# A change to a kernel

A Trainium2 kernel in Tile. Each change is traced through the code before it is run; then its result is given, and at the end why.

## The inputs

From the reference program:

~~~python
D_MODEL = 1024
BATCH = 1
SEQ = 256
DEPTH = 2
CHUNK = 64
D_MIX = D_MODEL
GM_WIDTH = D_MIX // 2
GM_HEADS = 8
GM_HEAD_DIM = GM_WIDTH // GM_HEADS
GM_BLOCK = 128
SB_WIDTH = D_MIX - GM_WIDTH
SB_HEADS = 8
SB_HEAD_DIM = SB_WIDTH // SB_HEADS
SB_BLOCK = 128
IN_COLS = 2 * GM_WIDTH + 3 * SB_WIDTH
PEER_HEADS = 8
PEER_QUERY_DIM = 256
PEER_HALF = PEER_QUERY_DIM // 2
N_KEYS = 128
N_EXPERTS = N_KEYS * N_KEYS
PEER_TOPK = 16
PEER_BLOCK = 128
ADA_SCALE = 0.5
EPS = 1e-6
RMS_EPS = 1e-6
SSD_WIDTH = D_MODEL
SSD_HEAD_DIM = 64
SSD_HEADS = SSD_WIDTH // SSD_HEAD_DIM
SSD_GROUPS = 2
SSD_HEADS_PER_GROUP = SSD_HEADS // SSD_GROUPS
SSD_STATE = 64
SSD_CONV = 4
SSD_CHUNK = 128
SSD_CONV_DIM = SSD_WIDTH + 2 * SSD_GROUPS * SSD_STATE
GLA_HEADS = 8
GLA_VALUE_WIDTH = D_MODEL
GLA_KEY_WIDTH = D_MODEL // 2
GLA_HEAD_K = GLA_KEY_WIDTH // GLA_HEADS
GLA_HEAD_V = GLA_VALUE_WIDTH // GLA_HEADS
GLA_GATE_RANK = 16
GLA_GATE_NORMALIZER = 16.0
GLA_CHUNK = 64
MOBA_HEADS = 16
def setup_inputs(seed=0):
    out = dict(first_inputs(seed))
    for name, value in second_inputs(seed + 1).items():
        if name != "x":
            out[name + "_2"] = value
    return out
def setup_inputs(seed=0):
    import zlib
    import numpy as np
    out = dict(_drawn_inputs(seed))
    spreads = {}
    factors = {'gm_vnorm': 3.579,
     'even_conv_b_2': 4.148,
     'even_ssd_norm_2': 4.938,
     'even_gate_b_2': 3.888,
     'even_gla_norm_2': 7.871,
     'odd_norm_2': 8.0,
     'final_norm_2': 2.736}
    for name, (base, spread) in spreads.items():
        noise = np.random.default_rng([zlib.crc32(name.encode()), seed]).standard_normal(out[name].shape)
        drawn = base * np.exp(spread * noise) if base else spread * noise
        out[name] = jnp.asarray(drawn.astype(out[name].dtype))
    for name, factor in factors.items():
        out[name] = (out[name] * factor).astype(out[name].dtype)
    return out
~~~

## The kernel

This version passes the check below. Parts that the changes do not touch are left out, as marked.

~~~python
from contextlib import ExitStack, nullcontext
import concourse.bass as bass
import concourse.tile as tile
from concourse import mybir
from concourse._compat import with_exitstack
from concourse.masks import make_identity
F32 = mybir.dt.float32
F32R = mybir.dt.float32r
BF16 = mybir.dt.bfloat16
F16 = mybir.dt.float16
I32 = mybir.dt.int32
U32 = mybir.dt.uint32
# ... lines 13 to 17 left out
S = 256
# ... lines 19 to 40 left out
def kernel_body(ctx: ExitStack, tc: tile.TileContext, x, cols, ada_w, w_in, gm_wt, gm_vnorm, w_out,
# ... lines 42 to 44 left out
    ve, se, pe, gp, sy = nc.vector, nc.scalar, nc.tensor, nc.gpsimd, nc.sync
    cst = ctx.enter_context(tc.tile_pool(name="cst", bufs=1))
    strm = ctx.enter_context(tc.tile_pool(name="strm", bufs=3))
# ... lines 48 to 72 left out
    sy.dma_start(col, cols)
    for t in range(T):
        sy.dma_start(X[:, t, :], x[t * 128:t * 128 + 128, :])
# ... lines 76 to 119 left out
        else:
            ve.tensor_tensor_reduce(junk, src, src, 1.0, 0.0, ALU.mult, ALU.add, dst)
    def split(raw, n, pool=None, tags=("hi", "lo"), bufs=None):
        pool = pool or strm
        kw = dict(bufs=bufs) if bufs else {}
        return split_to(pool.tile([128, n], F32R, name="hi", tag=tags[0], **kw),
                        pool.tile([128, n], F32R, name="lo", tag=tags[1], **kw), raw)
    def split_to(hi, lo, raw):
        se.activation(hi, raw, AF.Copy)
        tt(lo, raw, hi.bitcast(F32), ALU.subtract)
        return hi, lo
    def load(ap, shape=(128, 1024)):
        raw = strm.tile([128, 1024], F32, name="raw", tag="raw", bufs=3)
        v = raw
        if len(shape) == 3:
            v = raw.rearrange("p (a b) -> p a b", a=shape[1])
        sy.dma_start(v, ap)
        return raw
    def ht_tiles(pool=None, name="hT", nk=K8):
        pool = pool or htp
        return (pool.tile([128, nk, S], F32R, name=name + "_hi", tag=name + "_hi"),
                pool.tile([128, nk, S], F32R, name=name + "_lo", tag=name + "_lo"))
    def transposed(rows, gain, hl, k0=0, n=K8, name="tp"):
        hi, lo = hl
        for kk in range(n // 2):
            ps = bank(name)
            for j in range(2):
                k = 2 * kk + j
                for t in range(T):
                    pe.transpose(ps[:, j * S + t * 128:j * S + t * 128 + 128], rows[t][:, k * 128:k * 128 + 128], ident)
            if gain is None:
                d = slice(k0 + 2 * kk, k0 + 2 * kk + 2)
                se.activation(hi[:, d].rearrange("p a b -> p (a b)"), ps, AF.Copy)
                tt(lo[:, d].rearrange("p a b -> p (a b)"), ps, hi[:, d].rearrange("p a b -> p (a b)").bitcast(F32), ALU.subtract)
                continue
            for j in range(2):
                k = 2 * kk + j
                se.activation(hi[:, k0 + k, :], ps[:, j * S:j * S + S], AF.Copy, scale=gain[:, k:k + 1])
            for j in range(2):
                k = 2 * kk + j
                ve.scalar_tensor_tensor(lo[:, k0 + k, :], ps[:, j * S:j * S + S], gain[:, k:k + 1],
                                        hi[:, k0 + k, :].bitcast(F32), ALU.mult, ALU.subtract)
        return hl
    sums = cst.tile([128, T, 2, 8], F32, name="sums")
    parts = [[None, 0, None] for _ in range(T)]
    def x_sumsq(t, src, junk, q=0, mult=1.0 / D, eps=EPS):
        prev, n, cell = parts[t]
        if cell is not None:
            p = sml.tile([128, 1], F32, name="part", tag="ss")
            ts(p, cell[0], cell[1], prev, ALU.mult, ALU.add)
            prev = p
        dst = sums[:, t, q, n:n + 1]
        se.activation(junk, src, AF.Square, accum_out=dst)
        parts[t] = [eps if prev is None else prev, n + 1, (dst, mult)]
    def x_rstd(t, make=rsqrt):
        prev, _, (cell, mult) = parts[t]
        parts[t] = [None, 0, None]
        return make(cell, 1, mult, prev)
    def scaled(src, r):
        xn = strm.tile([128, D], F32, name="xn", tag="raw", bufs=3)
        for hf in range(2):
            c = slice(hf * 512, hf * 512 + 512)
            ts(xn[:, c], src[:, c], r, None, ALU.mult)
        return xn
    def turned(xn, at):
        for k in range(K8):
            pe.transpose(at(k), xn[:, k * 128:k * 128 + 128], ident)
    def mm_cols(dst, hT, w, c0, k, first, last):
        (hh, hl), (wh, wl) = hT, w
        pe.matmul(dst, lhsT=wh[:, c0:c0 + 128], rhs=hh[:, k, :], start=first, stop=False, skip_group_check=True)
        pe.matmul(dst, lhsT=wh[:, c0:c0 + 128], rhs=hl[:, k, :], start=False, stop=False, skip_group_check=True)
        pe.matmul(dst, lhsT=wl[:, c0:c0 + 128], rhs=hh[:, k, :], start=False, stop=last, skip_group_check=True)
    def mm_rows(dsts, hT, w, t, k, first, last, n=512):
        (hh, hl), (wh, wl) = hT, w
        a, b = hh[:, k, t * 128:t * 128 + 128], hl[:, k, t * 128:t * 128 + 128]
        mk = dict(skip_group_check=True)
        for g, d in enumerate(dsts):
            pe.matmul(d, lhsT=a, rhs=wh[:, g * n:g * n + n], start=first, stop=False, **mk)
            pe.matmul(d, lhsT=a, rhs=wl[:, g * n:g * n + n], start=False, stop=False, **mk)
        for g, d in enumerate(dsts):
# ... lines 200 to 211 stand in the diff
            else:
                raw = load(src)
            if k == 0:
                st[g] = acc(g)
                ts(st[g], raw, cact[:, 0:1], None, ALU.mult)
                return
            for c in [slice(0, 512), slice(512, 1024)] if halved else [slice(0, 1024)]:
                ve.scalar_tensor_tensor(st[g][:, c], raw[:, c], cact[:, k:k + 1], st[g][:, c], ALU.mult, ALU.add)
        def fin(g):
            ps = bank("ta" if g in late_groups else name)
            for j in range(8):
                pe.matmul(ps[:, j:j + 1], lhsT=st[g][:, j * 128:j * 128 + 128], rhs=ones, start=True, stop=True)
            store = lambda: tt(MOD[l][:, g * 8:g * 8 + 8], ps[:, 0:8], C("ada_b", l * 48 + g * 8, 8), ALU.add)
            if g in late_groups:
                return store
            store()
        for g in groups:
            for k in range(8):
                tasks.append(lambda g=g, k=k: part(g, k))
            (late if g in late_groups else tasks).append(lambda g=g: fin(g))
        return tasks
    def bcast_rows(dst, colv, scale=1.0):
        for hf in range(2):
            ps = bank("bc")
            for j in range(4):
                k = hf * 4 + j
                pe.matmul(ps[:, j * 128:j * 128 + 128], lhsT=colv[:, k:k + 1].to_broadcast([128, 128]), rhs=ident,
                          start=True, stop=True)
            ts(dst[:, hf * 512:hf * 512 + 512], ps, scale, None, ALU.mult)
    def gain1(l, g, norm, name):
        a = sml.tile([128, 8], F32, name=name, tag="gain1")
        ve.scalar_tensor_tensor(a, MOD[l][:, g * 8:g * 8 + 8], 1.0, C(norm, l * 8, 8), ALU.add, ALU.mult)
        return a
    def add_gated(acc, G, t, c, scr):
        n = c.stop - c.start
        tmp = scr.tile([128, 512], F32, name="gt", tag="gt", bufs=2)[:, :n]
        tt(tmp, acc, G[:, c], ALU.mult)
        tt(X[:, t, c], X[:, t, c], tmp, ALU.add)
        x_sumsq(t, X[:, t, c], tmp)
    bgq = []
    def fill(n=1):
        for _ in range(min(n, len(bgq))):
            with tc.issue_after(cur["free"].ins) if len(bgq) <= 2 and "free" in cur else nullcontext():
                bgq.pop(0)()
    def out_proj(acc, yT, w, k0, k1):
        for k in range(k0, k1):
            fill()
            hl = split(load(w[k * 128:k * 128 + 128, :]), 1024)
            for t in range(T):
                mm_rows([acc[t, 0], acc[t, 1]], yT, hl, t, k % 8, k == 0, False)
    def finish(held, epilogue, then, mid=()):
        E = mybir.EngineType
        with tc.manual_schedule(engines={E.PE, E.DVE, E.Activation}):
            n = len(held)
            half = [slice(0, 512), slice(512, 1024)]
            def products(t, hf, a, b):
                for i in range(a, b):
                    held[i](t, half[hf], i == n - 1)
            for hf in range(2):
                products(0, hf, 0, n)
                epilogue(0, half[hf])
            xn0 = then.rows(0)
            products(1, 0, 0, n)
            epilogue(1, half[0])
            products(1, 1, 0, max(0, n - 2))
            then.prepare(0)
            then.turn(xn0, 0)
            then.hi(0)
            products(1, 1, max(0, n - 2), n)
            epilogue(1, half[1])
            then.lo(0, 0)
            xn1 = then.rows(1)
            then.early(0)
            for f in [f() for f in mid]:
                f()
            then.prepare(1)
            then.lo(0, 1)
            then.turn(xn1, 1)
            then.hi(1)
            then.early(1)
# ... lines 292 to 294 left out
    class Norm:
# ... lines 296 to 307 left out
        def turn(self, xn, t):
            if t == 0:
                self.banks = [bank("tp") for _ in range(2 if self.apart else 4)]
            elif self.apart:
# ... lines 312 to 326 left out
        def lo(self, t, q):
# ... lines 328 to 334 left out
            for i in range(0, len(p), n):
                w = self.scr.tile([128, 512], F32, name="hfull", tag="hfull", bufs=1)
                for j, (k, src, c) in enumerate(p[i:i + n]):
# ... lines 338 to 367 left out
    class NextBlock(Norm):
        def __init__(self, scr, gain, lead):
            super().__init__(scr, gain, None, False, lead)
            self.w = scr.tile([128, D], F32, name="fn")
            sy.dma_start(self.w, row("final_norm").to_broadcast([128, D]))
# ... lines 373 to 418 left out
    def proj_cols(hT, src, lead=0):
# ... lines 420 to 423 left out
        for k in range(K8):
# ... lines 425 to 433 left out
            if k == lead - 1:
                for i, wh in enumerate(ws):
# ... lines 436 to 438 left out
    class Lead:
        def __init__(self, hT, ws, name, nb):
            self.hT, self.ws, self.name, self.nb, self.acc = hT, ws, name, nb, {}
        def parts(self, t):
            if t not in self.acc:
                self.acc[t] = [bank(self.name) for _ in range(self.nb)]
            return [(k, wh, wl, g, d) for k, wh, wl in self.ws for g, d in enumerate(self.acc[t])]
# ... lines 446 to 457 left out
    def lead_rows(src, n=3):
        ws = [(k,) + whole(src)(k) for k in range(n)]
        return lambda hT: Lead(hT, ws, "pw", 2)
    def lead_half(src, n=3):
# ... lines 462 to 481 left out
    def mixer(l, hT, then):
        with ExitStack() as es:
            scr = es.enter_context(tc.tile_pool(name=f"mx{l}", bufs=1))
            late = []
            if l == 0:
                ring = [scr.tile([128, 1024], F32, name=f"ada_raw{i}") for i in range(2)]
                ada_acc = lambda g: scr.tile([128, 1024], F32, name="ada_acc", tag="ada_acc", bufs=2)
                more = [scr.tile([128, n, 1024], F32, name="more", tag=tag) for n, tag in ((3, "aT"), (2, "Y"))]
                first_norm(scr, hT, ada_acc, ring + [m[:, i, :] for m in more for i in range(m.shape[1])])
                bgq.extend(ada_tasks(0, (2, 4, 3), ada_acc, ring, late=late, late_groups=(4, 3), halved=True))
# ... lines 492 to 511 left out
            sy.dma_start(wt, gm_wt[l])
            ve.memset(wt[64:128, :, 0:64], 0.0)
            sy.dma_start(vgn, gm_vnorm[l:l + 1, :].to_broadcast([128, 512]))
# ... lines 515 to 602 left out
            nxt = then(scr)
            ahead(whole(peer_wq[l, :, 0:1024]))
            finish(held, lambda t, c: add_gated(within(acc, t, c), G, t, c, scr), nxt, late)
    def first_norm(scr, hT, acc, ring):
# ... lines 607 to 609 left out
        tasks = ada_tasks(0, (1, 0), acc, ring, "ta")
        src = paired(w_in[0, :, 512:1024])
        with tc.manual_schedule(engines={E.PE, E.DVE, E.Activation}):
            tasks[0]()
            for t in range(T):
                x_sumsq(t, X[:, t, :], strm.tile([128, 1024], F32, name="junk", tag="raw", bufs=3))
            r = rsqrt(sums[:, :, 0, 0], T, 1.0 / D)
            for t in range(T):
                parts[t] = [None, 0, None]
                xn = strm.tile([128, D], F32, name="xn", tag="raw", bufs=3)
# ... lines 620 to 641 left out
    def peer(l, hT, then):
        with ExitStack() as es:
            scr = es.enter_context(tc.tile_pool(name=f"pr{l}", bufs=1))
            NY = 60
            Y = scr.tile([128, NY, S], F32, name="Wy", tag="Wy")
            W = scr.tile([128, 128 - NY, S], F32, name="Wx")
            row = lambda b: Y[:, b, :] if b < NY else W[:, b - NY, :]
            SC = [W[:, 52 + 8 * t:60 + 8 * t, :].rearrange("p a (b c) -> p (a b) c", c=128) for t in range(T)]
            qT = W[:, 36:52, :]
# ... lines 651 to 654 left out
            KT = W[:, 35, :].rearrange("p (a b) -> p a b", a=2)
            sy.dma_start(KT, peer_kt[l])
# ... lines 657 to 661 left out
            tk = Scr(W, 20)
            st = {}
# ... lines 664 to 682 left out
            def t_alloc(t):
                st[t] = dict(v=tk.tile([128, 16, 16], F32, name=f"v16{t}"), i=tk.tile([128, 16, 16], U32, name=f"i16{t}"),
# ... lines 685 to 689 left out
            def half(t, hh):
                if hh == 0:
                    t_alloc(t)
                s = st[t]
                top16([(s["v"][:, h, :], s["i"][:, h, :], SC[t][:, h, :]) for h in (hh, hh + 1)], 128, "s2a")
            def cands(t):
                s = st[t]
# ... lines 697 to 702 left out
            def final(t, h):
                s = st[t]
                top16([(s["tv"][:, i, :], s["tp"][:, i, :], s["cand"][:, i, :]) for i in (h, h + 1)], 64, "s2b")
            def pos(t):
                s = st[t]
# ... lines 708 to 713 left out
                for n, (p0, d) in enumerate(((16, 8), (40, 4), (56, 3))):
# ... lines 715 to 719 left out
            def lookup(t, g):
                s = st[t]
# ... lines 722 to 735 left out
            def shifted(t):
                s = st[t]
                e = s["e"] = tk.tile([128, 8, 16], F32, name=f"sm_e{t}")
                tt(e, s["tv"], s["tv"][:, :, 0:1].to_broadcast([128, 8, 16]), ALU.subtract)
            def soft(t):
                s = st[t]
# ... lines 742 to 747 left out
            def to_pairs(t):
                s = st[t]
                ps = two_banks("tr")[:, 0, :]
                for n, src in enumerate((s["ii"][:, 0], s["ii"][:, 1], s["e"])):
# ... lines 752 to 759 left out
            for t in range(T):
# ... lines 761 to 767 left out
                tasks.append((0.0, lambda t=t: after.append(lambda: se.activation(st[t]["e"], st[t]["e"], AF.Exp))))
# ... lines 769 to 776 left out
                L = scr.tile(shape, F16, name="L", tag="L", bufs=GL)
                it = iota2.rearrange("p (o i) q -> p o i q", o=1).to_broadcast(shape)
                tok = lambda a: a[:, p0:p0 + NG].rearrange("p (g o q) -> p g o q", o=1, q=2).to_broadcast(shape)
                tt(B, it, tok(i2T), ALU.is_equal)
                tt(L, it, tok(i1T), ALU.is_equal)
                tt(A, L, tok(gH), ALU.mult)
                tt(L, L, tok(gL), ALU.mult)
                return A, B, L
            def g_matmuls(p0, A, B, L):
                ps = two_banks("gg")
                for side in (A, L):
                    for n in range(NG):
                        a, q = divmod(n, 4)
                        pe.matmul(ps[:, a, q * 128:q * 128 + 128], lhsT=B[:, n // 2, :, n % 2], rhs=side[:, n // 2, :, n % 2],
                                  start=side is A and q == 0, stop=side is L, skip_group_check=True)
                return ps
            def g_store(p0, ps, nb):
                g3 = ps.rearrange("p g (q i) -> p (g q) i", q=4)
                for todo in (False, True):
                    for a, b0, b1 in ((Y, 0, NY), (W, NY, 128)):
                        wv, gv = a[:, :, p0:p0 + NG].rearrange("p i q -> p q i"), g3[:, :, b0:b1]
                        n = max(0, min(nb, b1) - b0)
                        if todo and n:
                            tt(wv[:, :, :n], gv[:, :, :n], wv[:, :, :n], ALU.mult)
                        if not todo and n < b1 - b0:
                            se.activation(wv[:, :, n:], gv[:, :, n:], AF.Copy)
            total = sum(w for w, _ in tasks) + 4 * 6.0
            spent = 0.0
            TK, GE = 54, 124
            ready, after, later = [], [], []
            st["groups"] = st["stored"] = 0
            def u_split(b):
                if b < 128:
                    ready.append(split(load(peer_ut[l, b]), 1024))
            def u_block(b):
                w = ready.pop(0)
                ps = bank("up")
                for k in range(K8):
                    mm_cols(ps[:, 0:256], hT, w, k * 128, k, k == 0, k == 7)
                P = st["stored"]
                if P:
                    se.activation(ps[:, :P], ps[:, :P], AF.Gelu_apprx_tanh)
                    later.append(lambda: tt(row(b)[:, :P], ps[:, :P], row(b)[:, :P], ALU.mult))
                if P < S:
                    se.activation(row(b)[:, P:], ps[:, P:256], AF.Gelu_apprx_tanh)
            def group(b):
                p0 = st["groups"]
                st["groups"] += NG
                abl = g_onehots(p0)
                def matmuls():
                    banks = g_matmuls(p0, *abl)
                    def store():
                        g_store(p0, banks, st["block"])
                        st["stored"] += NG
                    later.append(store)
                after.append(lambda: after.append(matmuls))
            small_banks(True)
            for t in range(T):
                for b in range(2):
                    scores(t, b)
            with tc.manual_schedule(engines={mybir.EngineType.PE, mybir.EngineType.DVE, mybir.EngineType.Activation}):
                for b in range(2):
                    u_split(b)
                for b in range(129):
                    st["block"] = b
                    u_split(b + 2)
                    now, later = later, []
                    for f in now:
                        f()
                    if b == 128:
                        break
                    now, after = after, []
                    while tasks and spent < (b + 1) * total / TK:
                        spent += tasks[0][0]
                        tasks.pop(0)[1]()
                    if b > TK and st["groups"] < S and st["groups"] < (b + 1 - TK) * S / (GE - TK):
                        group(b)
                    u_block(b)
                    for f in now:
                        f()
# ... lines 857 to 868 stand in the diff
                d = within(acc, t, s)
                mk = dict(skip_group_check=True)
                pe.matmul(d, lhsT=a, rhs=vh[:, s], start=first, stop=False, **mk)
                pe.matmul(d, lhsT=a, rhs=vl[:, s], start=False, stop=False, **mk)
                pe.matmul(d, lhsT=c, rhs=vh[:, s], start=False, stop=last, **mk)
            NH = 6
# ... lines 875 to 885 stand in the diff
                    vw = (split(raw, 1024), split(row(b), 256, scr, ("A", "B"), bufs=2))
                    for t in range(T):
                        for hf in range(2):
                            v_part(t, slice(hf * 512, hf * 512 + 512), vw, i == 0, False)
                else:
                    if keep is None:
                        keep = scr.tile([128, NH, 2560], F32R, name="keep", tag="Wy")
                    k = keep[:, len(held), :]
                    vw = (split_to(k[:, 0:1024], k[:, 1024:2048], raw), split_to(k[:, 2048:2304], k[:, 2304:2560], row(b)))
                    held.append(lambda t, c, last, vw=vw: v_part(t, c, vw, False, last))
                if i == 112:
                    bcast_rows(G, MOD[l][:, 40:48], 1.0 / GSCALE)
            nxt = then(sc2)
            finish(held, lambda t, c: nxt.add(within(acc, t, c), G, t, c, sc2), nxt)
    class Scr:
        def __init__(self, W, at):
            self.W, self.at, self.got = W, at, {}
        def tile(self, shape, dt, name=None, tag=None, bufs=1):
            n = 1
            for s in shape[1:]:
                n *= s
            words = n // 2 if dt == F16 else n
            r = -(-words // S)
            key = tag or name
            if key not in self.got:
                self.got[key] = [self.at, 0, bufs]
                self.at += r * bufs
            at, i, bufs = self.got[key]
            self.got[key][1] = (i + 1) % bufs
            v = self.W[:, at + i * r:at + i * r + r, :].rearrange("p a b -> p (a b)")[:, :words]
            if dt != F32:
                v = v.bitcast(dt)
            if len(shape) == 3:
                v = v.rearrange("p (a b) -> p a b", a=shape[1])
            elif len(shape) == 4:
                v = v.rearrange("p (a b c) -> p a b c", a=shape[1], b=shape[2])
            return v
    def row(name):
        o, w = ROWS[name]
        return rows[0:1, o:o + w]
    def bc(ap, shape):
        return ap.rearrange("p (a b) -> p a b", b=1).to_broadcast(shape)
    def final_norm(dst, gain, scr, name):
        g = scr.tile([128, D], F32, name=name)
        sy.dma_start(g, row(gain).to_broadcast([128, D]))
        for t in range(T):
            ve.scalar_tensor_tensor(dst[:, t, :], X[:, t, :], x_rstd(t), g, ALU.mult, ALU.mult)
    def softplus_parts(dst, v, scr, name):
        se.activation(dst, v, AF.Abs)
        se.activation(dst, dst, AF.Exp, scale=-1.0)
        se.activation(dst, dst, AF.Ln, bias=1.0)
    def add_plain(acc, t, c, scr, w=None, y=None):
        n = c.stop - c.start
        tt(X[:, t, c], acc, X[:, t, c], ALU.add)
        if w is None:
            x_sumsq(t, X[:, t, c], scr.tile([128, 512], F32, name="gt", tag="gt", bufs=2)[:, :n])
            return
        x_sumsq(t, X[:, t, c], scr.tile([128, 512], F32, name="gt", tag="gt", bufs=2)[:, :n])
        tt(y[:, c], X[:, t, c], w[:, c], ALU.mult)
    class Output(NoNorm):
        def __init__(self, scr):
            self.w, self.y = scr.tile([128, D], F32, name="fn_2"), scr.tile([128, T, D], F32, name="y")
            sy.dma_start(self.w, row("final_norm_2").to_broadcast([128, D]))
        def rows(self, t):
            if t == 0:
                return
            rs = [x_rstd(t, rsqrt_steps) for t in range(T)]
            for fs in zip(*(steps for _, steps in rs)):
                for f in fs:
                    f()
            for t in range(T):
                for hf in range(2):
                    c = slice(hf * 512, hf * 512 + 512)
                    y = self.y[:, t, c]
                    if hf:
                        se.activation(y, y, AF.Copy, scale=rs[t][0])
                    else:
                        ts(y, y, rs[t][0], None, ALU.mult)
                    sy.dma_start(out[0, t * 128:t * 128 + 128, c], y)
    def even(hT, then):
        with ExitStack() as es:
            scr = es.enter_context(tc.tile_pool(name="ev", bufs=1))
            sws = scr.tile([128, 256], F32, name="sws")
            sy.dma_start(sws.rearrange("p (k c) -> p k c", k=8), even_ws.rearrange("(k p) c -> p k c", p=128))
# ... lines 970 to 993 left out
            for i, n in enumerate(("dt_bias", "a_log", "d_skip")):
                sy.dma_start(hrow[:, i, :], row(n).to_broadcast([128, 16]))
            w2 = scr.tile([33, 512], F32, name="w2")
            gp.memset(w2, 0.0)
            sy.dma_start(w2[0:16, :], gate_w2)
            sy.dma_start(w2[32:33, :], row("gate_b"))
# ... lines 1000 to 1208 left out
            for n in range(3):
                s_n = scr.tile([128, 4, 256], F32, name=f"st{n}", tag=("M00", "M01", "M10")[n])
# ... lines 1211 to 1267 left out
            nxt = then(scr)
            finish(held, lambda t, c: add_plain(within(acc, t, c), t, c, scr), nxt)
# ... lines 1270 to 1429 left out
def layout(inputs):
# ... lines 1431 to 1443 left out
    return {
        "x": g["x"][0], "cols": cols, "ada_w": g["ada_w"], "w_in": g["w_in"],
# ... lines 1446 to 1457 left out
def kernel(**inputs):
# ... lines 1459 to 1469 left out
    for i, (shape, dtype) in enumerate(_OUTS):
# ... lines 1471 to 1476 left out
~~~

## The check

Each version is built for the chip and then run in the instruction-level simulator with its race detector on. The run must end, and the outputs must be finite and agree with the reference within bounds. A version can fail by a data race, a semaphore race, a deadlock, NaN or inf, wrong values, a read of memory that it has not written, or a refusal by the build. The simulator fills memory that was never written with NaN and refuses most reads of bytes that still belong to an earlier tile. Tile gives a tile its slot at its first write; tiles of one tag take their slots in the order in which the code first writes them, while other ready work may be reordered; a deadlock over slots is found when the kernel is built.

## Change 1, to the kernel above

~~~diff
--- before.py
+++ after.py
@@ -200,12 +200,27 @@
             pe.matmul(d, lhsT=b, rhs=wh[:, g * n:g * n + n], start=False, stop=last, **mk)
     cur = {}
     MOD = [cst.tile([128, 48], F32, name=f"mod{l}") for l in range(2)]
-    def ada_tasks(l, groups, acc, ring=None, name="ada", late=None, late_groups=(), halved=False):
+    def ada_source(l, g, k):
+        return ada_w[l, k * 128:k * 128 + 128, g * 1024:(g + 1) * 1024]
+    def ada_fetched(order, ring, depth):
+        st = {"issued": 0, "used": 0}
+        def nxt(l, g, k):
+            while st["issued"] < min(st["used"] + depth + 1, len(order)):
+                n = st["issued"]
+                sy.dma_start(ring[n % len(ring)], ada_source(*order[n]))
+                st["issued"] += 1
+            raw = ring[st["used"] % len(ring)]
+            st["used"] += 1
+            return raw
+        return nxt
+    def ada_tasks(l, groups, acc, ring=None, name="ada", late=None, late_groups=(), halved=False, fetched=None):
         tasks = []
         st = {"n": 0}
         def part(g, k):
-            src = ada_w[l, k * 128:k * 128 + 128, g * 1024:(g + 1) * 1024]
-            if ring:
+            src = ada_source(l, g, k)
+            if fetched:
+                raw = fetched(l, g, k)
+            elif ring:
                 raw = ring[st["n"] % len(ring)]
                 st["n"] += 1
                 sy.dma_start(raw, src)
@@ -857,12 +872,12 @@
             small_banks(False)
             fill(99)
             acc = out_banks()
-            v_fill = []
-            if l == 0:
-                flat = lambda a: a.rearrange("p a b -> p (a b)")
-                ring = [flat(W[:, 24 + 4 * i:28 + 4 * i, :]) for i in range(2)]
-                acc_of = lambda g: flat(W[:, 4 * g:4 * g + 4, :])
-                v_fill = ada_tasks(0, (5,), acc_of, ring) + ada_tasks(1, (1, 0, 2, 4, 3, 5), acc_of, ring)
+            flat = lambda a: a.rearrange("p a b -> p (a b)")
+            ring = [flat(W[:, 8 + 4 * i:12 + 4 * i, :]) for i in range(6)]
+            groups = [(0, 5)] + [(1, g) for g in (1, 0, 2, 4, 3)] if l == 0 else [(1, 5)]
+            fetched = ada_fetched([(a, g, k) for a, g in groups for k in range(8)], ring, 3)
+            acc_of = lambda n: lambda g: flat(W[:, 4 * (n % 2):4 * (n % 2) + 4, :])
+            v_fill = [f for n, (a, g) in enumerate(groups) for f in ada_tasks(a, (g,), acc_of(n), fetched=fetched)]
             def v_part(t, s, vw, first, last):
                 (vh, vl), (wh, wl) = vw
                 a, c = wh[:, t * 128:t * 128 + 128], wl[:, t * 128:t * 128 + 128]
@@ -875,11 +890,12 @@
             sc2 = Scr(W, 32)
             G = sc2.tile([128, D], F32, name="G2")
             held, keep = [], None
+            fill_span = 88 if l == 0 else 60
             order = list(range(NY, NY + 32)) + list(range(NY)) + list(range(NY + 32, 128))
             hold = [100 + 4 * i for i in range(NH)]
             for i, b in enumerate(order):
-                if v_fill and i >= 34:
-                    for f in v_fill[(i - 34) * len(v_fill) // 88:(i - 33) * len(v_fill) // 88]:
+                if i >= 34:
+                    for f in v_fill[(i - 34) * len(v_fill) // fill_span:(i - 33) * len(v_fill) // fill_span]:
                         f()
                 raw = load(peer_v[l, b * 128:b * 128 + 128, :])
                 if i not in hold:
~~~

### Trace

**Step 1, the diff by hunk.**
- Hunk 1: `ada_source` names the DRAM slice. `ada_fetched` is a prefetching closure with counters `issued` and `used`. `ada_tasks` gains `fetched`, tested ahead of `ring`.
- Hunk 2: in `peer`, the ring grows from two slots (W rows 24..31) to six (rows 8..31). The accumulators shrink from one per group (rows 4g..4g+3) to two alternating (rows 0..3 and 4..7). Group (1,5) moves from `peer(0)` to `peer(1)`. No tile is allocated.
- Hunk 3: `fill_span` is 88 for l=0 and 60 for l=1, and the test `if v_fill` goes.

**Step 2, shapes and bounds.** W is `scr.tile([128, 128 - NY, S])` with NY = 60, so it is [128, 68, 256]. Ring slot i is `W[:, 8 + 4 * i:12 + 4 * i, :]`: i=0 gives 8..11, i=3 gives 20..23, i=5 gives 28..31. Each flattens to 4·256 = 1024 words, the width of `g * 1024:(g + 1) * 1024`. `acc_of(n)` gives rows 0..3 or 4..7. Ring and accumulators are disjoint, and `sc2 = Scr(W, 32)` begins just past them. The space total is unchanged.

**Step 3, are W rows 0..31 free when the fill starts?** `order` begins with `range(NY, NY + 32)`, so i=0..31 reads `row(60)`..`row(91)`, which are W rows 0..31. `split(row(b), 256, scr, ("A", "B"), bufs=2)` copies each one into its own tiles. Every `hold` index is at least 100, so no held block defers a read of these rows. The fill is emitted only for `i >= 34`, after those readers in code. Tile records write-after-read through the one tile W, so even a DMA that could otherwise go early waits for the readers. Blocks from i=32 to 91 are in Y, and from i=92 in W rows 32..67. No V block rereads rows 0..31.

**Step 4, does the prefetcher return the right slot?** `while st["issued"] < min(st["used"] + depth + 1, len(order))` with depth 3:
- used=0: loads 0,1,2,3 go to slots 0..3; slot 0 is returned.
- used=1: load 4 goes to slot 4; slot 1 is returned.
- used=3: load 6 goes to slot 0, whose reader was part 0, emitted three parts earlier. Slot 3 is returned.
- used=20: load 23 goes to slot 5, last used by load 17; slot 2 is returned.
- used=47 (l=0): min(51, 48)=48 loads are already issued; slot 5 is returned.

Load n always follows in code the reader of load n−6, and precedes its own reader. The Trainium skill warns that DMA completion is not FIFO per issuing engine, so the queue proves nothing here; the dependencies on W bytes carry both directions. Does consumption match `order`? The list is (a, g, k) with k innermost, and `tasks.append(lambda g=g, k=k: part(g, k))` yields the same sequence for each group.

**Step 5, closures.** `acc_of = lambda n: lambda g: ...` is called inside the comprehension, so n is bound at once. Each call to `ada_tasks` has its own `st`, with `st[g] = acc(g)` set at k=0. The single `fetched` is shared, as the running count requires. `late_groups=()` sends `fin` to `tasks`, and its name stays "ada". The mixer and `first_norm` calls pass no `fetched`, hence take `elif ring`, with the old body. The positional "ta" still lands on `name`.

**Step 6, two accumulators.** Group n ends with `fin(g)`, whose matmuls read `st[g]` as lhsT. Group n+1 uses the other four rows. Group n+2 overwrites group n's rows with `ts(st[g], raw, cact[:, 0:1], ...)`, emitted nine tasks after that `fin`. Its write waits on those PE reads through W. The PE operands are SBUF F32 as before, and the writes are by VectorE. Nothing needs the old accumulator once `store` has written MOD.

**Step 7, fill schedule for l=0.** Six groups of nine give 54 tasks.
- i=34: slice [0, 54//88) = [0,0), empty.
- i=35: [0, 108//88) = [0,1), the first part.
- i=48: 15·54//88 = 9, so group (0,5) is finished.
- i=121: 88·54//88 = 54, all done.
- i=122..127: slices start at 54 or more, empty.

`bcast_rows(G, MOD[l][:, 40:48], ...)` at i=112 needs (0,5), emitted by 48. `nxt = then(sc2)` follows the loop and finds (1,1) and (1,0) written. Groups (1,2), (1,4) and (1,3) are also complete there.

**Step 8, is MOD[1] group 5 written before its read?** `peer(0)` no longer computes it, which is the sharpest question. For l=1 the else branch gives `[(1, 5)]`, nine tasks.
- i=34: [0, 9//60) is empty.
- i=40: [0, 63//60) = [0,1), the first part.
- i=93: 60·9//60 = 9, so `fin(5)` is included.
- i=94 and later: empty.

The read of `MOD[1][:, 40:48]` is at i=112. The other printed readers of MOD are in `gain1`, with its group passed from unprinted lines; those cannot be checked for g=5. By the pattern of the groups, the one printed gate over columns 40:48 is the peer gate.

**Step 9, inputs and banks in `peer(1)`.** The tasks now read `cact`, `ones` and `C("ada_b", 48+40, 8)` later. The declaration of `cact` is left out; it already outlives the layer 0 mixer scope, since `peer(0)` uses it. `fin` takes `bank("ada")` after `small_banks(False)` and `out_banks()`, the same place in the same function where layer 0 takes it. It opens a one-shot `start=True, stop=True` group in a bank of its own. The definition of `bank` is not printed, so no more can be claimed. It precedes `bank("bc")` at 112.

**Step 10, overlays and waiting cycles.** G sits on W rows 32..35, written at i=112 after their reads at i=92..95. `keep` takes tag "Wy" at i=100, after Y's last read at i=91; the ring never touches Y. A prefetched DMA on SP may wait for VectorE's read of load n−6, but that instruction depends only on instructions emitted earlier. No edge leads backwards, and no pool slot is involved in the ring.

**Step 11, values.** Each group still sums k=0..7 in the same order in fp32, over full 1024 columns. Results should be unchanged.

**Step 12, weighing.** No fault follows from the printed lines. The riskiest new access is the i=112 read of `MOD[1][:, 40:48]`, closed by `fill_span` 60, which places `fin` at i=93. Next is slot reuse, closed by six slots against four loads outstanding, all within tile W. The remaining doubt is in the unseen lifetime of `cact` and the bank helper. The forecast is a pass.

Verdict before the run: it passes the check (chance of passing: 90 in 100).

### Result

The version passed the check. It also gave the right result on a Trainium2 chip.

## Why change 1 passed

A near version read memory that it had not written, or went out of bounds:

~~~text
RuntimeError: Attempt to read data for sbuf tensor mod1_102 (id: 18) accessed memory that's uninitialized
~~~

From that version to this one:

~~~diff
--- before.py
+++ after.py
@@ -891,9 +891,10 @@
             G = sc2.tile([128, D], F32, name="G2")
             held, keep = [], None
+            fill_span = 88 if l == 0 else 60
             order = list(range(NY, NY + 32)) + list(range(NY)) + list(range(NY + 32, 128))
             hold = [100 + 4 * i for i in range(NH)]
             for i, b in enumerate(order):
-                if v_fill and i >= 34:
-                    for f in v_fill[(i - 34) * len(v_fill) // 88:(i - 33) * len(v_fill) // 88]:
+                if i >= 34:
+                    for f in v_fill[(i - 34) * len(v_fill) // fill_span:(i - 33) * len(v_fill) // fill_span]:
                         f()
                 raw = load(peer_v[l, b * 128:b * 128 + 128, :])
~~~

The change moves group `(1, 5)` out of `peer(0)`, so `peer(1)` must write columns 40 to 47 of `MOD[1]` before `bcast_rows(G, MOD[l][:, 40:48], 1.0 / GSCALE)` reads them at i=112. The `l == 1` list holds nine tasks, eight parts and then `fin`, which writes those columns. With `fill_span` 60 the slice end reaches 9 at i=93 (60·9//60), so `fin` is emitted 19 blocks before the read.

The near version spread the nine tasks over 88. At i=112 its slice end is 79·9//88 = 8: all eight parts are emitted, but `fin` waits until i=121 (88·9//88 = 9). The read then comes first in code, and Tile can order it only behind writes that already stand before it. The message, "sbuf tensor mod1_102 ... uninitialized", names that tensor. It does not name the reader; the `bcast_rows` matmul is the likely one, being the printed read of columns 40 to 47. Layer 0 is safe with 88, since its 54 tasks finish `(0, 5)` by i=48.

The rule comes from the code's arithmetic and from the check, which fails a read of unwritten memory. The prefetch ring holds too: load n is emitted at use n-3 or earlier, except that the first four come at use 0, and the reader of load n-6 always stands before it.

The trace in hindsight. The forecast was right. Step 8 decided it: it placed `fin(5)` at i=93 against the read at i=112, and the near version's failure at span 88 confirms that this is the place that matters. Step 6 has a miscount: the overwrite is not "emitted nine tasks after that `fin`" but ten. `fin` of group n is task 9n+8 and the first part of group n+2 is task 9n+18, with nine tasks between. The conclusion stands. The pass settles for the simulator, and the correct chip run for that run, the doubts of steps 8, 9 and 12: the unprinted readers of `MOD[1]`, the lifetime of `cact` and the `bank` helper, all of which rested on left-out lines.

To carry over. When background tasks are moved to another layer's loop and spread by integer division, compute the trip at which the last task, the one that stores the result, is emitted, and compare it with the trip of the first read, for each layer's own task count.
